# A change to a kernel

A Trainium2 kernel in Tile for eight cores. Each change is traced through the code before it is run; then its result is given, and at the end why.

## The inputs

From the reference program:

~~~python
D_MODEL = 1024
BATCH = 1
SEQ = 2048
DEPTH = 2
GRID_W = 64
CTX_LEN = 256
N_MIXERS = 2
N_A = (DEPTH + 1) // 2
N_B = DEPTH // 2
N_HEADS = 8
NOPE_DIM = 128
ROPE_DIM = 64
V_DIM = 128
Q_LORA = 384
KV_LORA = 256
ATTN_W = N_HEADS * V_DIM
MLA_IN = Q_LORA + KV_LORA + ROPE_DIM + ATTN_W
ROPE_BASE = 10000.0
Q_BLOCK = 128
CONV_W = D_MODEL
CONV_K = 31
CONV_PAD = CONV_K // 2
EPS = 1e-6
kernel_name = "hybrid_mla_conformer_prefix_dit"
_drawn_inputs = setup_float32
def setup_float32(seed: int = 0) -> dict:
    key = jax.random.key(0)
    ks = iter(jax.random.split(key, 32))
    f32 = jnp.float32
    def nrm(shape, scale):
        return jax.random.normal(next(ks), shape, f32) * scale
    d = D_MODEL
    return {
        "x": nrm((BATCH, SEQ, d), 1.0),
        "c": nrm((BATCH, d), 1.0),
        "ctx": nrm((BATCH, CTX_LEN, d), 1.0),
        "c_ctx": nrm((d,), 1.0),
        "w_mod": nrm((DEPTH, d, 3 * d), 0.3 * d ** -0.5),
        "b_mod": nrm((DEPTH, 3 * d), 0.01),
        "g_pre": 1.0 + nrm((DEPTH, d), 0.02),
        "g_post": 1.0 + nrm((DEPTH, d), 0.02),
        "mla_w_in": nrm((N_A, d, MLA_IN), d ** -0.5),
        "mla_g_q": 1.0 + nrm((N_A, Q_LORA), 0.02),
        "mla_w_uq": nrm((N_A, Q_LORA, N_HEADS * (NOPE_DIM + ROPE_DIM)), Q_LORA ** -0.5),
        "mla_g_kv": 1.0 + nrm((N_A, KV_LORA), 0.02),
        "mla_w_ukv": nrm((N_A, KV_LORA, N_HEADS * (NOPE_DIM + V_DIM)), KV_LORA ** -0.5),
        "mla_w_o": nrm((N_A, ATTN_W, d), ATTN_W ** -0.5),
        "cv_w_in": nrm((N_B, d, 3 * CONV_W), d ** -0.5),
        "cv_w_dw": nrm((N_B, CONV_K, 1, CONV_W), CONV_K ** -0.5),
        "cv_b_dw": nrm((N_B, CONV_W), 0.01),
        "cv_g_ln": 1.0 + nrm((N_B, CONV_W), 0.02),
        "cv_b_ln": nrm((N_B, CONV_W), 0.01),
        "cv_w_o": nrm((N_B, CONV_W, d), CONV_W ** -0.5),
    }
def setup_float32(seed=0):
    import zlib
    import numpy as np
    out = dict(_drawn_inputs(seed))
    spreads = {}
    factors = {'ctx': 5.01,
     'c_ctx': 3.106,
     'b_mod': 3.262,
     'g_pre': 8.0,
     'g_post': 8.0,
     'mla_g_q': 8.0,
     'mla_g_kv': 8.0,
     'cv_b_dw': 46.778,
     'cv_g_ln': 35.909,
     'cv_b_ln': 64.0}
    for name, (base, spread) in spreads.items():
        noise = np.random.default_rng([zlib.crc32(name.encode()), seed]).standard_normal(out[name].shape)
        drawn = base * np.exp(spread * noise) if base else spread * noise
        out[name] = __import__('jax').numpy.asarray(drawn.astype(out[name].dtype))
    for name, factor in factors.items():
        out[name] = (out[name] * factor).astype(out[name].dtype)
    return out
def setup_inputs():
    return {k: jnp.asarray(v).astype(jnp.bfloat16) for k, v in setup_float32(0).items()}
~~~

## The kernel

This version passes the check below.

~~~python
import math
import numpy as np
import concourse.bass as bass
from concourse import mybir
ACT = mybir.ActivationFunctionType
ALU = mybir.AluOpType
AX = mybir.AxisListType
BF = mybir.dt.bfloat16
F16 = mybir.dt.float16
F32 = mybir.dt.float32
CORES = ("core_a", "core_b", "hbm")
GROUPS = [list(range(8))]
EPS = 1e-6
NT = 320
def input_shard_spec():
    return {
        "ctx": (None, CORES, None),
        "w_mod": (None, None, CORES),
        "b_mod": (None, CORES),
        "mla_w_uq": (None, None, CORES),
        "mla_w_ukv": (None, None, CORES),
    }
def _rope_tables():
    half = 32
    freqs = (1.0 / (10000.0 ** (np.arange(0, half, 2, dtype=np.float32) / half))).astype(np.float32)
    t = np.arange(2048)
    rows = (t // 64).astype(np.float32)
    cols = (t % 64).astype(np.float32)
    ar = rows[None, :] * freqs[:, None]
    ac = cols[None, :] * freqs[:, None]
    cos = np.concatenate([np.cos(ar), np.cos(ar), np.cos(ac), np.cos(ac)], 0)
    sin = np.concatenate([-np.sin(ar), np.sin(ar), -np.sin(ac), np.sin(ac)], 0)
    return np.concatenate([cos, sin], 0).astype(np.float16)
def kernel(tc, ins, outs):
    nc = tc.nc
    tq_np = _rope_tables()
    tk_np = np.zeros((8, 128, 288), np.float16)
    for r in range(8):
        tk_np[r, :, 0:256] = tq_np[:, 256 * r:256 * r + 256]
        tk_np[r, 0:64, 256:288] = 1.0
    mask_np = np.ones((8, 128, 32), np.float16)
    mask_np[0, :, 0:16] = 0.0
    mask_np[7, :, 16:32] = 0.0
    e_np = (np.arange(128)[:, None] % 64 == np.arange(128)[None, :] % 64).astype(np.float16)
    i32_np = (0.5 * (np.arange(128)[:, None] % 32 == np.arange(32)[None, :])).astype(np.float16)
    eye_np = np.eye(128, dtype=np.float16)
    tq_d = nc.inline_tensor((tq_np.astype(np.float32) / math.sqrt(192.0)).astype(np.float16), name="ropeq")
    tk_d = nc.inline_tensor(tk_np, name="ropek")
    mask_d = nc.inline_tensor(mask_np, name="halomask")
    e_d = nc.inline_tensor(e_np, name="foldmat")
    i32_d = nc.inline_tensor(i32_np, name="eyestack")
    eye_d = nc.inline_tensor(eye_np, name="eye16")
    u_dram = nc.dram_tensor("u_scratch", [1024, 288], F16, kind="Internal")
    wd_dram = nc.dram_tensor("wd_scratch", [1024, 32], BF, kind="Internal")
    pool_cm = tc.sbuf_pool(name="sb", bufs=1)
    psum_cm = tc.psum_pool(name="ps", bufs=1)
    with pool_cm as sb, psum_cm as ps:
        cur = [0]
        def alloc(shape, dt, name, at=None):
            n = mybir.dt.size(dt)
            for s in shape[1:]:
                n *= s
            n = (n + 31) // 32 * 32
            if at is None:
                off = cur[0]
                cur[0] += n
            else:
                off = at[0]
                at[0] += n
            return sb.tile(shape, dt, name=name, offset=off)
        banks = [ps.tile([128, 512], F32, name=f"bank{i}") for i in range(8)]
        ident = alloc([128, 128], F16, "ident")
        identb = alloc([128, 128], BF, "identb")
        ones = alloc([128, 128], BF, "ones")
        emat = alloc([128, 128], F16, "emat")
        i32m = alloc([128, 32], F16, "i32m")
        maskt = alloc([128, 32], F16, "maskt")
        eps = alloc([128, 1], F32, "eps")
        vecs = alloc([128, 56], F32, "vecs")
        mall0 = alloc([128, 8, 6], F32, "mall0")
        mall1 = alloc([128, 8, 4], F32, "mall1")
        msend0 = alloc([128, 6], F32, "msend0")
        msend1 = alloc([128, 4], F32, "msend1")
        coef = alloc([128, 64], F32, "coef")
        gp1 = alloc([1, 1024], BF, "gp1")
        gg1bc = alloc([128, 1024], F16, "gg1bc")
        xT = alloc([128, 8, NT], BF, "xT")
        sg = alloc([128, 8, 288], F16, "sg")
        wo = alloc([128, 8, 1024], BF, "wo")
        cwo = alloc([128, 8, 1024], BF, "cwo")
        r_x = [cur[0] - 16384]
        xin2 = alloc([128, 3, 1024], BF, "xin2", r_x)
        wc = alloc([128, 256, 32], F16, "wc")
        osend = alloc([128, 8, 288], F16, "osend")
        ot = alloc([128, 8, 288], F16, "ot")
        small = alloc([128, 64], F32, "small")
        sxx = alloc([128, 288], F32, "sxx")
        r1 = [cur[0]]
        win = alloc([128, 8, 704], BF, "win", r1)
        wm0 = alloc([128, 8, 384], BF, "wm0", r1)
        wm1 = alloc([128, 8, 384], BF, "wm1", r1)
        wkr = alloc([128, 8, 128], BF, "wkr", r1)
        r1b = [cur[0]]
        cwin = alloc([128, 8, 2048], BF, "cwin", r1b)
        r1g = [max(r1[0], r1b[0])]
        r1h = [r1g[0]]
        wing = alloc([128, 8, 1024], BF, "wing", r1g)
        cwing = alloc([128, 8, 1024], BF, "cwing", r1h)
        r1_end = r1g[0]
        r2_start = r1_end
        r2 = [r2_start]
        kvall = alloc([128, 3, 8, 288], F16, "kvall", r2)
        cqall = alloc([128, 3, 8, 256], F16, "cqall", r2)
        h = alloc([128, 8, NT], F16, "h", r2)
        wd = alloc([32, 1024], BF, "wd", r2)
        wdT = alloc([128, 8, 32], BF, "wdT", r2)
        wv = alloc([128, 8, 4, 8], BF, "wv", r2)
        r2f = [r2[0]]
        xin = alloc([128, 3, 1024], BF, "xin", r2f)
        vrow = alloc([56, 128], BF, "vrow", r2f)
        xn = alloc([128, 3, 1024], F16, "xn", r2f)
        cvec = alloc([128, 2, 8], BF, "cvec", r2f)
        csil = alloc([128, 8, 2], F16, "csil", r2f)
        csig = alloc([128, 2, 8], F32, "csig", r2f)
        bmt = alloc([1, 2, 384], BF, "bmt", r2f)
        rs0 = alloc([128, NT], F16, "rs0", r2f)
        lnt = alloc([128, NT], F32, "lnt", r2f)
        lsq = alloc([128, 5, 288], BF, "lsq", r2f)
        rsq = alloc([128, 2, 288], F16, "rsq", r2f)
        kvsend = alloc([128, 3, 288], F16, "kvsend", r2f)
        cqsend = alloc([128, 3, 256], F16, "cqsend", r2f)
        tk = alloc([128, 288], F16, "tk", r2f)
        abk = alloc([128, 288], F16, "abk", r2f)
        r2b = [r2[0]]
        ab = alloc([128, 512], F16, "ab", r2b)
        pt_ = [alloc([128, 2304], F16, f"p{i}", r2b) for i in range(2)]
        ptr = [alloc([128, 18, 128], F16, f"ptr{i}", r2b) for i in range(3)]
        on = [alloc([128, 128], F16, f"on{i}", r2b) for i in range(2)]
        mx = [alloc([128, 8], F32, f"mx{i}", r2b) for i in range(4)]
        r2a = [max(r2f[0], r2b[0])]
        uq = alloc([128, 3, 256], BF, "uq", r2a)
        ukv = alloc([128, 2, 256], BF, "ukv", r2a)
        qn = alloc([128, 2048], F16, "qn", r2a)
        qr = alloc([128, 2048], F16, "qr", r2a)
        kn = alloc([128, 2304], F16, "kn", r2a)
        v = alloc([128, 18, 129], F16, "v", r2a)
        tq = alloc([128, 2048], F16, "tq", r2a)
        r2c = [r2_start]
        og = alloc([128, 8, 288], F16, "og", r2c)
        yg = alloc([128, 8, 288], F16, "yg", r2c)
        ysq = alloc([128, 4, 288], BF, "ysq", r2c)
        yg2 = alloc([128, 4, 288], BF, "yg2", r2c)
        xy = alloc([128, 4, 288], BF, "xy", r2c)
        x1 = alloc([128, 8, 288], F16, "x1", r2c)
        h1 = alloc([128, 8, 288], F16, "h1", r2c)
        rsy = alloc([128, 288], F16, "rsy", r2c)
        rs1 = alloc([128, 288], F16, "rs1", r2c)
        lny = alloc([128, 288], F32, "lny", r2c)
        s1t = alloc([128, 288], F32, "s1t", r2c)
        x1tok = alloc([128, 2, 1024], F16, "x1tok", r2c)
        usb = alloc([128, 8, 288], F16, "usb", r2c)
        usig = alloc([128, 2, 288], F16, "usig", r2c)
        ush = alloc([128, 3, 4, 264], F16, "ush", r2c)
        gs = alloc([128, 8, 256], F16, "gs", r2c)
        cT = alloc([128, 8, 256], F16, "cT", r2c)
        csq = alloc([128, 8, 256], BF, "csq", r2c)
        mu = alloc([128, 256], F32, "mu", r2c)
        mu16 = alloc([128, 256], F16, "mu16", r2c)
        var = alloc([128, 256], F32, "var", r2c)
        rl = alloc([128, 256], F16, "rl", r2c)
        z = alloc([128, 8, 256], F16, "z", r2c)
        dg = alloc([128, 8, 128], BF, "dg", r2c)
        yf = alloc([128, 2, 1024], F16, "yf", r2c)
        outsb = alloc([128, 2, 1024], BF, "outsb", r2c)
        r2d = [r1[0] * 0 + cur[0]]
        every = [alloc([128, 8, 1024], BF, f"every{t}", r2d) for t in range(2)]
        E_ = mybir.EngineType
        order_cm = tc.manual_schedule(engines={E_.PE, E_.DVE, E_.Activation, E_.SP, E_.Pool})
        with order_cm:
            pid = nc.sync.partition_id()
            xd = ins["x"][0]
            nc.scalar.preload_act_table_set("silu_and_others")
            nc.sync.dma_start(out=xin[:, 0, :], in_=xd[bass.ds(pid * 256, 128), :])
            nc.sync.dma_start(out=xin[:, 1, :], in_=xd[bass.ds(pid * 256 + 128, 128), :])
            nc.scalar.dma_start(out=cvec[:, 0, :], in_=ins["c"][0].rearrange("(p k) -> p k", p=128))
            nc.scalar.dma_start(out=cvec[:, 1, :], in_=ins["c_ctx"].rearrange("(p k) -> p k", p=128))
            nc.scalar.dma_start(out=xin[32:64, 2, :], in_=ins["ctx"][0])
            nc.sync.dma_start(out=xin[0:16, 2, :], in_=xd[bass.ds((pid * 256 + 2032) % 2048, 16), :])
            nc.sync.dma_start(out=xin[16:32, 2, :], in_=xd[bass.ds((pid * 256 + 256) % 2048, 16), :])
            nc.sync.dma_start(out=wm0[:], in_=ins["w_mod"][0].rearrange("(p k) n -> p k n", p=128))
            nc.scalar.dma_start(out=ident[:], in_=eye_d[:, :])
            nc.gpsimd.dma_start(out=vrow[0:8, :], in_=ins["g_pre"][0].rearrange("(k n) -> k n", n=128))
            nc.gpsimd.dma_start(out=bmt[:], in_=ins["b_mod"][:, :].unsqueeze(0))
            for i, ap in enumerate([ins["g_pre"][1], ins["g_post"][0], ins["cv_b_dw"][0], ins["cv_g_ln"][0], ins["cv_b_ln"][0]]):
                nc.gpsimd.dma_start(out=vrow[8 * i + 8:8 * i + 16, :], in_=ap.rearrange("(k n) -> k n", n=128))
            nc.gpsimd.dma_start(out=vrow[48:51, :], in_=ins["mla_g_q"][0].rearrange("(k n) -> k n", n=128))
            nc.gpsimd.dma_start(out=vrow[51:53, :], in_=ins["mla_g_kv"][0].rearrange("(k n) -> k n", n=128))
            nc.vector.memset(ones[:], 1.0)
            nc.vector.memset(eps[:], EPS)
            nc.vector.memset(small[:, 0:3], 1024.0)
            nc.vector.memset(v[:, :, 128:129], 1.0)
            nc.vector.memset(wdT[:], 0.0)
            nc.vector.memset(osend[:, 0, 0:16], 0.0)
            nc.vector.memset(osend[:, 7, 16:32], 0.0)
            w = ins["mla_w_in"][0].rearrange("(k p) n -> p k n", p=128)
            nc.sync.dma_start(out=win[:, 0:4, :], in_=w[:, 0:4, 0:704])
            nc.sync.dma_start(out=tk[:], in_=tk_d[bass.ds(pid, 1), :, :].rearrange("o p n -> p (o n)"))
            nc.sync.dma_start(out=emat[:], in_=e_d[:, :])
            nc.scalar.activation(csil[:].rearrange("p k s -> p s k"), cvec[:], ACT.Silu)
            nc.scalar.preload_act_table_set("natural_log_exp_and_others")
            mps = banks[7]
            def modulation(l, wm, ns):
                for i in range(3):
                    o = mps[:, i * 2:i * 2 + ns]
                    for k in range(8):
                        nc.tensor.matmul(o, lhsT=wm[:, k, 128 * i:128 * i + 128], rhs=csil[:, k, 0:ns], start=k == 0, stop=False)
                    nc.tensor.matmul(o, lhsT=bmt[0:1, l, 128 * i:128 * i + 128], rhs=ones[0:1, 0:ns], start=False, stop=True)
            def gather(dst, src, pattern):
                with tc.collective(replica_groups=GROUPS, shared_outs=[dst], sems=1) as cc:
                    (recv,) = cc.sems
                    inc = cc.remote_dma_broadcast_einops(dst, src, remote_sem=recv, repeat=pattern)
                    cc.wait_inc(recv, inc, acquire=[dst])
            def rstd(out, src, tmp, n):
                nc.scalar.activation(tmp, src, ACT.Ln, bias=eps[0:tmp.shape[0], :], scale=1.0 / n)
                nc.scalar.activation(out, tmp, ACT.Exp, scale=-0.5)
            nc.scalar.activation(xn[:, 0, :].bitcast(BF), xin[:, 0, :], ACT.Square, accum_out=small[:, 0:1])
            nc.vector.tensor_copy(identb[:], ident[:])
            nc.vector.tensor_tensor_reduce(xn[:, 1, :].bitcast(BF), xin[:, 1, :], xin[:, 1, :], 1.0, 0.0, ALU.mult, ALU.add, small[:, 1:2])
            nc.scalar.activation(xn[0:64, 2, :].bitcast(BF), xin[0:64, 2, :], ACT.Square, accum_out=small[0:64, 2:3])
            rstd(small[:, 8:11], small[:, 0:3], small[:, 4:7], 1024)
            modulation(0, wm0, 2)
            nc.vector.tensor_copy(msend0[:], mps[:, 0:6])
            for t in range(3):
                np_ = 128 if t < 2 else 64
                nc.vector.tensor_scalar(xn[0:np_, t, :], xin[0:np_, t, :], small[0:np_, 8 + t:9 + t], None, op0=ALU.mult)
            gather(mall0[:], msend0[:], "R p f -> S p R f")
            nc.gpsimd.memset(win[0:1, 4, 0:1], 0.0)
            nc.sync.dma_start(out=win[:, 4:8, :], in_=w[:, 4:8, 0:704])
            nc.sync.dma_start(out=uq[:, :, 0:192], in_=ins["mla_w_uq"][0].rearrange("(k p) n -> p k n", p=128))
            nc.sync.dma_start(out=ukv[:], in_=ins["mla_w_ukv"][0].rearrange("(k p) n -> p k n", p=128))
            nc.sync.dma_start(out=wing[:, :, 0:512], in_=w[:, :, 704:1216])
            nc.sync.dma_start(out=tq[:], in_=tq_d[:, :])
            vps = banks[6][:].bitcast(BF)
            nc.tensor.transpose(vps[:, 0:8], vrow[0:8, :], identb[0:8, 0:8])
            nc.vector.tensor_copy(vecs[:, 0:8], vps[:, 0:8])
            G_PRE0, G_PRE1, G_POST0, B_DW, G_LN, B_LN = (vecs[:, 8 * i:8 * i + 8] for i in range(6))
            g_q = vecs[:, 48:51]
            g_kv = vecs[:, 51:53]
            m0 = mall0[:].rearrange("p r (i s) -> p (r i) s", s=2)
            a_x, a_c, gg0, a1 = (coef[:, 8 * i:8 * i + 8] for i in range(4))
            nc.vector.scalar_tensor_tensor(a_x, m0[:, 8:16, 0], 1.0, G_PRE0, op0=ALU.add, op1=ALU.mult)
            nc.vector.scalar_tensor_tensor(a_c, m0[:, 8:16, 1], 1.0, G_PRE0, op0=ALU.add, op1=ALU.mult)
            side = banks[4][:].bitcast(F16)[:, 0:512].rearrange("p (k n) -> p k n", n=64)
            for k in range(8):
                ks = slice(128 * k, 128 * k + 128)
                nc.tensor.transpose(side[:, k, :], xn[0:64, 2, ks], ident[0:64, 0:64])
            for k in range(8):
                bk = banks[k % 4][:].bitcast(F16)
                ks = slice(128 * k, 128 * k + 128)
                nc.tensor.transpose(bk[:, 0:128], xn[:, 0, ks], ident[:])
                nc.tensor.transpose(bk[:, 128:256], xn[:, 1, ks], ident[:])
                nc.vector.tensor_scalar(h[:, k, 32:288], bk[:, 0:256], a_x[:, k:k + 1], m0[:, k, 0:1], op0=ALU.mult, op1=ALU.add)
                nc.scalar.activation(h[:, k, 288:320], side[:, k, 32:64], ACT.Identity, bias=m0[:, k, 1:2], scale=a_c[:, k:k + 1])
            nc.vector.tensor_tensor(h[:, :, 0:32], side[:, :, 0:32], a_x.unsqueeze(2).to_broadcast([128, 8, 32]), op=ALU.mult)
            nc.vector.tensor_tensor(h[:, :, 0:32], h[:, :, 0:32], m0[:, 0:8, 0].unsqueeze(2).to_broadcast([128, 8, 32]), op=ALU.add)
            def rotate(eng, wt, s0, d0):
                src = wt[:, :, s0:s0 + 64].rearrange("p k (a b i) -> p k a b i", a=2, b=2)
                dst = wt[:, :, d0:d0 + 64].rearrange("p k (a b i) -> p k a b i", a=2, b=2)
                return src, dst
            nc.vector.tensor_copy(wkr[:, :, 0:64], win[:, :, 640:704])
            src = win[:, :, 640:704].rearrange("p k (a b i) -> p k a b i", a=2, b=2)
            dst = wkr[:, :, 64:128].rearrange("p k (a b i) -> p k a b i", a=2, b=2)
            for b in range(2):
                nc.vector.tensor_copy(dst[:, :, :, b, :], src[:, :, :, 1 - b, :])
            kvps = [banks[6][:, 0:288], banks[5][:, 0:288]]
            krps = banks[4][:, 0:288]
            sk = banks[7][:, 0:288]
            cqps = [banks[1][:, 0:256], banks[1][:, 256:512], banks[2][:, 0:256]]
            for k in range(8):
                for j in range(2):
                    nc.tensor.matmul(kvps[j], lhsT=win[:, k, 384 + 128 * j:512 + 128 * j], rhs=h[:, k, 32:320], start=k == 0, stop=k == 7)
            for j in range(2):
                nc.scalar.activation(lsq[:, j, :], kvps[j], ACT.Square)
            for k in range(8):
                nc.tensor.matmul(krps, lhsT=wkr[:, k, :], rhs=h[:, k, 32:320], start=k == 0, stop=k == 7)
            for j in range(2):
                nc.tensor.matmul(sk, lhsT=ones[:], rhs=lsq[:, j, :], start=j == 0, stop=j == 1)
            nc.vector.tensor_tensor(abk[:], krps, tk[:], op=ALU.mult)
            rstd(rsq[:, 0, :], sk, lnt[:, 0:288], 256)
            vps = banks[3][:].bitcast(BF)
            nc.tensor.transpose(vps[:, 608:661], vrow[0:53, :], identb[0:53, 0:53])
            nc.vector.tensor_copy(vecs[:, 8:53], vps[:, 616:661])
            for j in range(2):
                nc.vector.scalar_tensor_tensor(kvsend[:, j, :], kvps[j], g_kv[:, j:j + 1], rsq[:, 0, :], op0=ALU.mult, op1=ALU.mult)
            nc.tensor.matmul(banks[0][:, 0:288], lhsT=emat[:], rhs=abk[:], start=True, stop=True)
            nc.scalar.copy(kvsend[:, 2, :], banks[0][:, 0:288])
            gather(kvall[:], kvsend[:], "R p c f -> S p c R f")
            for j in range(3):
                for k in range(8):
                    nc.tensor.matmul(cqps[j], lhsT=win[:, k, 128 * j:128 * j + 128], rhs=h[:, k, 32:288], start=k == 0, stop=k == 7)
                nc.scalar.activation(lsq[:, 2 + j, 0:256], cqps[j], ACT.Square)
            sq_ = banks[3][:, 0:256]
            def gate_mm(m):
                gp = banks[4 + m % 4][:, 0:288]
                for k in range(8):
                    nc.tensor.matmul(gp, lhsT=wing[:, k, 128 * m:128 * m + 128], rhs=h[:, k, 0:288], start=k == 0, stop=k == 7)
                return gp
            def gate_act(m):
                nc.scalar.activation(sg[:, m, :], banks[4 + m % 4][:, 0:288], ACT.Silu)
            gate_mm(0)
            for j in range(3):
                nc.tensor.matmul(sq_, lhsT=ones[:], rhs=lsq[:, 2 + j, 0:256], start=j == 0, stop=j == 2)
            rstd(rsq[:, 1, 0:256], sq_, lnt[:, 0:256], 384)
            for j in range(3):
                nc.vector.scalar_tensor_tensor(cqsend[:, j, :], cqps[j], g_q[:, j:j + 1], rsq[:, 1, 0:256], op0=ALU.mult, op1=ALU.mult)
            src = uq[:, :, 128:192].rearrange("p k (a b i) -> p k a b i", a=2, b=2)
            dst = uq[:, :, 192:256].rearrange("p k (a b i) -> p k a b i", a=2, b=2)
            gather(cqall[:], cqsend[:], "R p c f -> S p c R f")
            for ap in [wm1[0:1, 0, 0:1], wing[0:1, 0, 512:513]]:
                nc.gpsimd.memset(ap, 0.0)
            for b in range(2):
                nc.vector.tensor_copy(dst[:, :, :, b, :], src[:, :, :, 1 - b, :])
            nc.sync.dma_start(out=wm1[:], in_=ins["w_mod"][1].rearrange("(p k) n -> p k n", p=128))
            nc.sync.dma_start(out=wing[:, :, 512:1024], in_=w[:, :, 1216:1728])
            nc.sync.dma_start(out=i32m[:], in_=i32_d[:, :])
            nc.sync.dma_start(out=wd[0:31, :], in_=ins["cv_w_dw"][0, :, 0, :])
            nc.sync.dma_start(out=gp1[:], in_=ins["g_post"][1:2, :])
            nc.sync.dma_start(out=maskt[:], in_=mask_d[bass.ds(pid, 1), :, :].rearrange("o p n -> p (o n)"))
            for m in range(1, 4):
                gate_mm(m)
                gate_act(m - 1)
            gate_act(3)
            nc.scalar.preload_act_table_set("natural_log_exp_and_others")
            nc.vector.tensor_tensor(gg0, m0[:, 16:24, 0], G_POST0, op=ALU.mult)
            SC = 1.0 / math.sqrt(192.0)
            kv_f = kvall[:].rearrange("p c r f -> p c (r f)")
            cq_f = cqall[:].rearrange("p c r f -> p c (r f)")
            kchunks = [(0, 512), (512, 512), (1024, 512), (1536, 512), (2048, 256)]
            for i, (c0, n) in enumerate(kchunks):
                bk = banks[i % 4][:, 0:n]
                for c in range(2):
                    nc.tensor.matmul(bk, lhsT=ukv[:, c, 0:128], rhs=kv_f[:, c, c0:c0 + n], start=c == 0, stop=c == 1)
                nc.scalar.copy(kn[:, c0:c0 + n], bk)
            for i in range(5):
                bk = banks[4 + i % 4]
                nt_ = 4 if i < 4 else 2
                for j in range(nt_):
                    t0 = (4 * i + j) * 128
                    for c in range(2):
                        nc.tensor.matmul(bk[:, 128 * j:128 * j + 128], lhsT=kv_f[:, c, t0:t0 + 128], rhs=ukv[:, c, 128:256], start=c == 0, stop=c == 1)
                nc.vector.tensor_copy(v[:, 4 * i:4 * i + nt_, 0:128], bk[:, 0:128 * nt_].rearrange("p (t n) -> p t n", n=128))
            def queries(i, bks):
                c0 = 512 * i
                for c in range(3):
                    nc.tensor.matmul(bks[0][:], lhsT=uq[:, c, 0:128], rhs=cq_f[:, c, c0:c0 + 512], start=c == 0, stop=c == 2)
                nc.scalar.activation(qn[:, c0:c0 + 512], bks[0][:], ACT.Copy, scale=SC)
                for c in range(3):
                    nc.tensor.matmul(bks[1][:], lhsT=uq[:, c, 128:256], rhs=cq_f[:, c, c0:c0 + 512], start=c == 0, stop=c == 2)
                nc.vector.tensor_tensor(qr[:, c0:c0 + 512], bks[1][:], tq[:, c0:c0 + 512], op=ALU.mult)
            queries(0, [banks[5], banks[6]])
            kr = kv_f[:, 2, :]
            cw = ins["cv_w_in"][0].rearrange("(k p) n -> p k n", p=128)
            wow = ins["mla_w_o"][0].rearrange("(k p) n -> p k n", p=128)
            obank = banks[7]
            otp = obank[:].bitcast(F16)[:, 512:640]
            ring = [0]
            def chunk(i, j, use):
                c0, n = kchunks[j]
                bk = banks[ring[0] % 7]
                ring[0] += 1
                use.append(bk)
                qs = slice(128 * i, 128 * i + 128)
                nc.tensor.matmul(bk[:, 0:n], lhsT=qn[:, qs], rhs=kn[:, c0:c0 + n], start=True, stop=False)
                nc.tensor.matmul(bk[:, 0:n], lhsT=qr[:, qs], rhs=kr[:, c0:c0 + n], start=False, stop=True)
                nc.vector.reduce_max(mx[i % 4][:, j:j + 1], bk[:, 0:n], axis=AX.X)
            def values(i, c_lo, c_hi):
                pt = ptr[i % 3]
                for c in range(c_lo, c_hi):
                    nc.tensor.matmul(obank[:, 0:129], lhsT=pt[:, c, :], rhs=v[:, c, :], start=c == 0, stop=c == 17)
                if c_hi == 18:
                    m = mx[i % 4]
                    m = mx[i % 4]
                    nc.vector.reciprocal(m[:, 6:7], obank[:, 128:129])
                    nc.vector.tensor_scalar(on[i % 2][:], obank[:, 0:128], m[:, 6:7], None, op0=ALU.mult)
            def turn(t):
                nc.tensor.transpose(otp, on[t % 2][:], ident[:])
                r, o = t // 2, 32 + 128 * (t % 2)
                nc.vector.tensor_copy(osend[:, r, o:o + 128], otp)
                if t % 2 == 1 and r < 7:
                    nc.gpsimd.tensor_copy(osend[:, r + 1, 0:16], osend[:, r, 272:288])
                if t % 2 == 0 and r > 0:
                    nc.gpsimd.tensor_copy(osend[:, r - 1, 16:32], osend[:, r, 32:48])
            def head(i):
                use = []
                chunk(i, 0, use)
                chunk(i, 1, use)
                if i >= 3:
                    values(i - 3, 0, 9)
                chunk(i, 2, use)
                if i >= 3:
                    values(i - 3, 9, 18)
                chunk(i, 3, use)
                chunk(i, 4, use)
                m = mx[i % 4]
                nc.vector.tensor_reduce(m[:, 5:6], m[:, 0:5], AX.X, ALU.max, negate=True)
                if i >= 3:
                    turn(i - 3)
                return use
            def softmax(i, use):
                p = pt_[i % 2]
                for (c0, n), bk in zip(kchunks, use):
                    nc.scalar.activation(p[:, c0:c0 + n], bk[:, 0:n], ACT.Exp, bias=mx[i % 4][:, 5:6])
                if i < 15:
                    nc.sync.dma_start_transpose(out=ptr[i % 3][:], in_=p[:])
                    nc.sync.dma_start(out=cwin[:, i // 2, 1024 * (i % 2):1024 * (i % 2) + 1024], in_=cw[:, i // 2, 1024 * (i % 2):1024 * (i % 2) + 1024])
                    if i % 2 == 1:
                        nc.sync.dma_start(out=wo[:, i // 2, :], in_=wow[:, i // 2, :])
            def ring_pair():
                ring[0] += 2
                return [banks[(ring[0] - 2) % 7], banks[(ring[0] - 1) % 7]]
            def side_work():
                modulation(1, wm1, 1)
                nc.vector.tensor_copy(msend1[:, 0:3], mps[:, 0:6].rearrange("p (i s) -> p i s", s=2)[:, :, 0])
                nc.vector.memset(msend1[:, 3:4], 0.0)
                wps = obank[:].bitcast(BF)
                for m in range(8):
                    nc.tensor.transpose(wps[:, m * 32:m * 32 + 31], wd[0:31, 128 * m:128 * m + 128], identb[0:31, 0:31])
                nc.vector.tensor_copy(wdT[:, :, 0:31], wps[:, 0:256].rearrange("p (m t) -> p m t", t=32)[:, :, 0:31])
                nc.gpsimd.dma_start(out=wd_dram[:, :].rearrange("(m p) t -> p m t", p=128), in_=wdT[:])
                for s in range(4):
                    for g in range(4):
                        nc.gpsimd.dma_start(out=wv[32 * s:32 * s + 32, :, g, :], in_=wd_dram[:, 8 * s:8 * s + 8].rearrange("(m g c) j -> g c m j", g=4, c=32)[g])
                nc.gpsimd.tensor_tensor(
                    wc[:],
                    i32m[:].unsqueeze(1).to_broadcast([128, 256, 32]),
                    wv[:].rearrange("p m g j -> p (m g j)").unsqueeze(2).to_broadcast([128, 256, 32]),
                    op=ALU.mult,
                )
            for i in range(16):
                use = head(i)
                if i < 3:
                    queries(i + 1, ring_pair())
                if i == 1:
                    side_work()
                softmax(i, use)
            nc.sync.dma_start(out=cwin[:, 7, 1024:2048], in_=cw[:, 7, 1024:2048])
            nc.sync.dma_start(out=wo[:, 7, :], in_=wow[:, 7, :])
            nc.sync.dma_start(out=xin2[:, 0:2, :], in_=xd[bass.ds(pid * 256, 256), :].rearrange("(t p) n -> p t n", p=128))
            nc.sync.dma_start(out=xin2[0:16, 2, :], in_=xd[bass.ds((pid * 256 + 2032) % 2048, 16), :])
            nc.sync.dma_start(out=xin2[16:32, 2, :], in_=xd[bass.ds((pid * 256 + 256) % 2048, 16), :])
            def flip(j):
                c0, n = kchunks[j]
                bk = banks[ring[0] % 7][:].bitcast(F16)
                ring[0] += 1
                for c in range(n // 128):
                    nc.tensor.transpose(bk[:, 128 * c:128 * c + 128], pt_[1][:, c0 + 128 * c:c0 + 128 * c + 128], ident[:])
                nc.vector.tensor_copy(ptr[15 % 3][:, c0 // 128:(c0 + n) // 128, :], bk[:, 0:n].rearrange("p (c q) -> p c q", q=128))
            def gate_late(m):
                gp = banks[ring[0] % 7][:, 0:288]
                ring[0] += 1
                for k in range(8):
                    nc.tensor.matmul(gp, lhsT=wing[:, k, 128 * m:128 * m + 128], rhs=h[:, k, 0:288], start=k == 0, stop=k == 7)
                nc.scalar.activation(sg[:, m, :], gp, ACT.Silu)
            values(13, 0, 18)
            flip(0)
            turn(13)
            flip(1)
            gate_late(4)
            flip(2)
            flip(3)
            flip(4)
            values(14, 0, 18)
            turn(14)
            values(15, 0, 18)
            gate_late(5)
            turn(15)
            gate_late(6)
            gate_late(7)
            nc.scalar.preload_act_table_set("natural_log_exp_and_others")
            for t in range(3):
                np_ = 128 if t < 2 else 32
                xb = banks[t][:].bitcast(BF)
                for k in range(8):
                    nc.tensor.transpose(xb[:, k * np_:(k + 1) * np_], xin2[0:np_, t, 128 * k:128 * k + 128], identb[0:np_, 0:np_])
                pv = xb[:, 0:8 * np_].rearrange("p (k n) -> p k n", k=8)
                if t < 2:
                    nc.vector.tensor_copy(xT[:, :, 32 + 128 * t:160 + 128 * t], pv)
                else:
                    nc.vector.tensor_copy(xT[:, :, 0:32], pv)
            sq8 = pt_[0][:].bitcast(BF).rearrange("p (k n) -> p k n", k=8)
            for k in range(8):
                nc.scalar.activation(sq8[:, k, :], xT[:, k, 0:288], ACT.Square)
                nc.tensor.matmul(banks[3][:, 0:288], lhsT=ones[:], rhs=sq8[:, k, :], start=k == 0, stop=k == 7)
            nc.vector.tensor_copy(sxx[:], banks[3][:, 0:288])
            with tc.collective(replica_groups=GROUPS, shared_outs=[ot[:], mall1[:]], sems=2) as cc:
                ra, rb = cc.sems
                ia = cc.remote_dma_broadcast_einops(ot[:], osend[:], remote_sem=ra, rearrange="R p S f -> S p R f")
                ib = cc.remote_dma_broadcast_einops(mall1[:], msend1[:], remote_sem=rb, repeat="R p f -> S p R f")
                cc.wait_inc(ra, ia, acquire=[ot[:]])
                cc.wait_inc(rb, ib, acquire=[mall1[:]])
            nc.gpsimd.memset(cwing[0:1, 0, 0:1], 0.0)
            nc.gpsimd.memset(cwo[0:1, 0, 0:1], 0.0)
            nc.sync.dma_start(out=cwing[:], in_=cw[:, :, 2048:3072])
            nc.sync.dma_start(out=cwo[:], in_=ins["cv_w_o"][0].rearrange("(k p) n -> p k n", p=128))
            for k in range(8):
                nc.vector.tensor_tensor(og[:, k, :], ot[:, k, :], sg[:, k, :], op=ALU.mult)
            sy, sxy, syy = (banks[i][:, 0:288] for i in (5, 6, 7))
            def y_mm(ms, k):
                for m in ms:
                    nc.tensor.matmul(banks[m % 5][:, 0:288], lhsT=wo[:, k, 128 * m:128 * m + 128], rhs=og[:, k, :], start=k == 0, stop=k == 7)
            def y_out(m):
                yp = banks[m % 5][:, 0:288]
                nc.scalar.activation(ysq[:, m % 4, :], yp, ACT.Square)
                nc.vector.tensor_scalar(yg[:, m, :], yp, gg0[:, m:m + 1], None, op0=ALU.mult)
                nc.scalar.activation(yg2[:, m % 4, :], yg[:, m, :], ACT.Square)
                nc.vector.tensor_tensor(xy[:, m % 4, :], yg[:, m, :], xT[:, m, 0:288], op=ALU.mult)
            def y_sum(m):
                for o, t in ((sy, ysq), (sxy, xy), (syy, yg2)):
                    nc.tensor.matmul(o, lhsT=ones[:], rhs=t[:, m % 4, :], start=m == 0, stop=m == 7)
            for k in range(8):
                y_mm((0, 1, 2), k)
            for m in range(3):
                y_out(m)
            for m in range(3, 8):
                for k in range(8):
                    y_mm((m,), k)
                y_out(m)
                y_sum(m - 3)
            for m in range(5, 8):
                y_sum(m)
            rstd(rsy[:], sy, lny[:], 1024)
            m1 = mall1[:, :, 0:3]
            m1c = coef[:, 40:64]
            nc.vector.tensor_copy(m1c.rearrange("p (r i) -> p r i", i=3), m1)
            nc.vector.scalar_tensor_tensor(a1, m1c[:, 8:16], 1.0, G_PRE1, op0=ALU.add, op1=ALU.mult)
            gcol = m1c[:, 16:24]
            for k in range(8):
                nc.gpsimd.tensor_scalar(dg[:, k, :], identb[:], gcol[:, k:k + 1], None, op0=ALU.mult)
            nc.vector.tensor_tensor(s1t[:], syy, rsy[:], op=ALU.mult)
            nc.vector.scalar_tensor_tensor(s1t[:], sxy, 2.0, s1t[:], op0=ALU.mult, op1=ALU.add)
            nc.vector.tensor_tensor(s1t[:], s1t[:], rsy[:], op=ALU.mult)
            nc.vector.tensor_tensor(s1t[:], s1t[:], sxx[:], op=ALU.add)
            nc.vector.tensor_scalar(s1t[:], s1t[:], 0.0, None, op0=ALU.max)
            rstd(rs1[:], s1t[:], lny[:], 1024)
            nc.scalar.preload_act_table_set("silu_and_others")
            def x1_step(k):
                nc.vector.tensor_tensor(yg[:, k, :], yg[:, k, :], rsy[:], op=ALU.mult)
                nc.vector.tensor_tensor(x1[:, k, :], yg[:, k, :], xT[:, k, 0:288], op=ALU.add)
            def h1_step(k):
                nc.vector.tensor_tensor(og[:, k, :], x1[:, k, :], rs1[:], op=ALU.mult)
                nc.vector.tensor_scalar(h1[:, k, :], og[:, k, :], a1[:, k:k + 1], m1c[:, k:k + 1], op0=ALU.mult, op1=ALU.add)
                nc.gpsimd.tensor_tensor(h1[:, k, 0:32], h1[:, k, 0:32], maskt[:], op=ALU.mult)
            for k in range(3):
                x1_step(k)
            for k in range(8):
                h1_step(k)
                if k < 5:
                    x1_step(k + 3)
            for k in range(8):
                nc.tensor.matmul(banks[6 + k // 4][:, 128 * (k % 4):128 * (k % 4) + 128], lhsT=ones[:], rhs=dg[:, k, :], start=True, stop=True)
            for i in range(2):
                nc.tensor.matmul(banks[4 + i][:], lhsT=ones[0:1, :], rhs=gp1[0:1, 512 * i:512 * i + 512], start=True, stop=True)
                nc.scalar.copy(gg1bc[:, 512 * i:512 * i + 512], banks[6 + i][:])
            def ba_mm(m, k):
                nc.tensor.matmul(banks[2 * (m % 2)][:, 0:288], lhsT=cwin[:, k, 1024 + 128 * m:1152 + 128 * m], rhs=h1[:, k, :], start=k == 0, stop=k == 7)
                nc.tensor.matmul(banks[2 * (m % 2) + 1][:, 0:288], lhsT=cwin[:, k, 128 * m:128 * m + 128], rhs=h1[:, k, :], start=k == 0, stop=k == 7)
            def ba_out(m):
                b1 = banks[2 * (m % 2)][:, 0:288]
                b0 = banks[2 * (m % 2) + 1][:, 0:288]
                th = usig[:, m % 2, :]
                nc.scalar.activation(th, b1, ACT.Tanh, scale=0.5)
                nc.vector.scalar_tensor_tensor(usb[:, m, 16:272], th[:, 32:288], 1.0, b0[:, 32:288], op0=ALU.add, op1=ALU.mult)
                nc.vector.scalar_tensor_tensor(usb[:, m, 0:16], th[:, 0:16], 1.0, b0[:, 0:16], op0=ALU.add, op1=ALU.mult)
                nc.vector.scalar_tensor_tensor(usb[:, m, 272:288], th[:, 16:32], 1.0, b0[:, 16:32], op0=ALU.add, op1=ALU.mult)
                dr = u_dram[128 * m:128 * m + 128, :]
                nc.sync.dma_start(out=dr, in_=usb[:, m, :])
                for s in range(4):
                    nc.sync.dma_start(out=ush[32 * s:32 * s + 32, m % 3, :, 0:263], in_=dr.rearrange("(g c) n -> c g n", c=32)[:, :, 8 * s + 1:8 * s + 264])
            def conv(m):
                cp = banks[4][:, 0:256]
                for j in range(8):
                    for g in range(4):
                        nc.tensor.matmul(cp[32 * g:32 * g + 32, :], lhsT=wc[:, (m * 4 + g) * 8 + j, :], rhs=ush[:, m % 3, g, j:j + 256], start=j == 0, stop=j == 7, tile_position=(0, 32 * g))
                nc.scalar.activation(cT[:, m, :], cp, ACT.Identity, bias=B_DW[:, m:m + 1])
                nc.scalar.activation(csq[:, m, :], cp, ACT.Square, bias=B_DW[:, m:m + 1])
            def ln_sum(m):
                nc.tensor.matmul(banks[6][:, 0:256], lhsT=ones[:], rhs=cT[:, m, :], start=m == 0, stop=m == 7)
                nc.tensor.matmul(banks[7][:, 0:256], lhsT=ones[:], rhs=csq[:, m, :], start=m == 0, stop=m == 7)
            def g_mm(m):
                b2 = banks[m % 4][:, 0:256]
                for k in range(8):
                    nc.tensor.matmul(b2, lhsT=cwing[:, k, 128 * m:128 * m + 128], rhs=h1[:, k, 32:288], start=k == 0, stop=k == 7)
            def g_out(m):
                nc.scalar.activation(gs[:, m, :], banks[m % 4][:, 0:256], ACT.Silu)
            for k in range(8):
                ba_mm(0, k)
                ba_mm(1, k)
            ba_out(0)
            ba_out(1)
            for i in range(2):
                nc.vector.tensor_tensor(gg1bc[:, 512 * i:512 * i + 512], banks[4 + i][:], gg1bc[:, 512 * i:512 * i + 512], op=ALU.mult)
            for t in range(2):
                tp = banks[5][:].bitcast(F16)
                for k in range(8):
                    nc.tensor.transpose(tp[:, 128 * k:128 * k + 128], x1[:, k, 32 + 128 * t:160 + 128 * t], ident[:])
                nc.vector.tensor_copy(x1tok[:, t, :], tp)
            for m in range(2, 8):
                for k in range(8):
                    ba_mm(m, k)
                ba_out(m)
                conv(m - 2)
                if m >= 3:
                    ln_sum(m - 3)
            g_mm(0)
            g_mm(1)
            g_out(0)
            g_out(1)
            ln_sum(5)
            conv(6)
            g_mm(2)
            g_mm(3)
            g_out(2)
            g_out(3)
            ln_sum(6)
            nc.scalar.preload_act_table_set("natural_log_exp_and_others")
            conv(7)
            g_mm(4)
            ln_sum(7)
            for m in range(5, 8):
                g_mm(m)
            nc.vector.tensor_scalar(mu[:], banks[6][:, 0:256], 1.0 / 1024, None, op0=ALU.mult)
            nc.vector.tensor_tensor(var[:], mu[:], mu[:], op=ALU.mult)
            nc.vector.scalar_tensor_tensor(var[:], banks[7][:, 0:256], 1.0 / 1024, var[:], op0=ALU.mult, op1=ALU.subtract)
            nc.vector.tensor_scalar(var[:], var[:], 0.0, None, op0=ALU.max)
            nc.scalar.activation(var[:], var[:], ACT.Ln, bias=eps[:])
            nc.scalar.activation(rl[:], var[:], ACT.Exp, scale=-0.5)
            nc.vector.tensor_copy(mu16[:], mu[:])
            for m in range(8):
                nc.vector.tensor_tensor(cT[:, m, :], cT[:, m, :], mu16[:], op=ALU.subtract)
            for m in range(4, 8):
                g_out(m)
            for m in range(8):
                nc.vector.tensor_tensor(cT[:, m, :], cT[:, m, :], rl[:], op=ALU.mult)
                nc.scalar.activation(z[:, m, :], cT[:, m, :], ACT.Silu, bias=B_LN[:, m:m + 1], scale=G_LN[:, m:m + 1])
                if m >= 1:
                    nc.vector.tensor_tensor(z[:, m - 1, :], z[:, m - 1, :], gs[:, m - 1, :], op=ALU.mult)
            nc.vector.tensor_tensor(z[:, 7, :], z[:, 7, :], gs[:, 7, :], op=ALU.mult)
            nc.scalar.preload_act_table_set("natural_log_exp_and_others")
            for t in range(2):
                for k in range(8):
                    for i in range(2):
                        nc.tensor.matmul(banks[4 + 2 * t + i][:], lhsT=z[:, k, 128 * t:128 * t + 128], rhs=cwo[:, k, 512 * i:512 * i + 512], start=k == 0, stop=k == 7)
            for t in range(2):
                st = small[:, 16 + 8 * t:24 + 8 * t]
                for i in range(2):
                    nc.scalar.activation(yf[:, t, 512 * i:512 * i + 512].bitcast(BF), banks[4 + 2 * t + i][:], ACT.Square, accum_out=st[:, i:i + 1])
                nc.vector.tensor_tensor(st[:, 2:3], st[:, 0:1], st[:, 1:2], op=ALU.add)
                rstd(st[:, 3:4], st[:, 2:3], st[:, 4:5], 1024)
                for i in range(2):
                    sl = slice(512 * i, 512 * i + 512)
                    nc.vector.scalar_tensor_tensor(yf[:, t, sl], banks[4 + 2 * t + i][:], st[:, 3:4], gg1bc[:, sl], op0=ALU.mult, op1=ALU.mult)
                    nc.vector.tensor_tensor(outsb[:, t, sl], yf[:, t, sl], x1tok[:, t, sl], op=ALU.add)
                gather(every[t][:], outsb[:, t, :], "R p f -> S p R f")
                nc.sync.dma_start(out=outs[0][0].rearrange("(r t p) f -> p r t f", p=128, t=2)[:, :, t, :], in_=every[t][:])
~~~

## The check

Each version is built for the chip and then run in the instruction-level simulator with its race detector on. The run must end, and the outputs must be finite and agree with the reference within bounds. A version can fail by a data race, a semaphore race, a deadlock, NaN or inf, wrong values, a read of memory that it has not written, or a refusal by the build. The simulator fills memory that was never written with NaN and refuses most reads of bytes that still belong to an earlier tile. Tile gives a tile its slot at its first write; tiles of one tag take their slots in the order in which the code first writes them, while other ready work may be reordered; a deadlock over slots is found when the kernel is built. The race detector takes semaphore waits and drains, with what follows from them, as order. Queue order serves between TensorE's matmuls and transposes, except in the row-tile case below; on another engine it does not order a compute instruction's write after an earlier compute instruction's read, whatever the distance. It also counts as data races, when nothing orders them, two engines on one PSUM bank and 32-partition quadrant, reads included; two matmuls from different row tiles of one tiling mode into one bank and quadrant; and two Pool instructions in which different Q7 cores both read or both write the same 16 partitions, the cores being counted from each operand's start partition. A wait on an engine's compute instruction covers its earlier compute instructions. Most reads of SBUF or PSUM bytes last written under another tensor's name are refused, padding included.

## Change 1, to the kernel above

~~~diff
--- before.py
+++ after.py
@@ -2,6 +2,8 @@
 import numpy as np
 import concourse.bass as bass
 from concourse import mybir
+from concourse.libnrt import PhysicalAddress
+from concourse.replica_groups import get_dma_mask_from_physical, logical_to_physical_core_id
 ACT = mybir.ActivationFunctionType
 ALU = mybir.AluOpType
 AX = mybir.AxisListType
@@ -20,6 +22,8 @@
         "mla_w_uq": (None, None, CORES),
         "mla_w_ukv": (None, None, CORES),
     }
+def phys_of(logical, node):
+    return PhysicalAddress.from_phys(logical_to_physical_core_id(logical, node), node_id=node)
 def _rope_tables():
     half = 32
     freqs = (1.0 / (10000.0 ** (np.arange(0, half, 2, dtype=np.float32) / half))).astype(np.float32)
@@ -650,15 +654,33 @@
                 for k in range(8):
                     for i in range(2):
                         nc.tensor.matmul(banks[4 + 2 * t + i][:], lhsT=z[:, k, 128 * t:128 * t + 128], rhs=cwo[:, k, 512 * i:512 * i + 512], start=k == 0, stop=k == 7)
-            for t in range(2):
-                st = small[:, 16 + 8 * t:24 + 8 * t]
-                for i in range(2):
-                    nc.scalar.activation(yf[:, t, 512 * i:512 * i + 512].bitcast(BF), banks[4 + 2 * t + i][:], ACT.Square, accum_out=st[:, i:i + 1])
-                nc.vector.tensor_tensor(st[:, 2:3], st[:, 0:1], st[:, 1:2], op=ALU.add)
-                rstd(st[:, 3:4], st[:, 2:3], st[:, 4:5], 1024)
-                for i in range(2):
-                    sl = slice(512 * i, 512 * i + 512)
-                    nc.vector.scalar_tensor_tensor(yf[:, t, sl], banks[4 + 2 * t + i][:], st[:, 3:4], gg1bc[:, sl], op0=ALU.mult, op1=ALU.mult)
-                    nc.vector.tensor_tensor(outsb[:, t, sl], yf[:, t, sl], x1tok[:, t, sl], op=ALU.add)
-                gather(every[t][:], outsb[:, t, :], "R p f -> S p R f")
-                nc.sync.dma_start(out=outs[0][0].rearrange("(r t p) f -> p r t f", p=128, t=2)[:, :, t, :], in_=every[t][:])
+            P2P = mybir.EngineType.Pool
+            with tc.collective(replica_groups=GROUPS, shared_outs=[every[0][:], every[1][:]], sems=2) as cc:
+                for t in range(2):
+                    st = small[:, 16 + 8 * t:24 + 8 * t]
+                    for i in range(2):
+                        nc.scalar.activation(yf[:, t, 512 * i:512 * i + 512].bitcast(BF), banks[4 + 2 * t + i][:], ACT.Square, accum_out=st[:, i:i + 1])
+                    nc.vector.tensor_tensor(st[:, 2:3], st[:, 0:1], st[:, 1:2], op=ALU.add)
+                    rstd(st[:, 3:4], st[:, 2:3], st[:, 4:5], 1024)
+                    for i in range(2):
+                        sl = slice(512 * i, 512 * i + 512)
+                        nc.vector.scalar_tensor_tensor(yf[:, t, sl], banks[4 + 2 * t + i][:], st[:, 3:4], gg1bc[:, sl], op0=ALU.mult, op1=ALU.mult)
+                        nc.vector.tensor_tensor(outsb[:, t, sl], yf[:, t, sl], x1tok[:, t, sl], op=ALU.add)
+                    for arm in tc.SwitchCoreId([P2P], n=128):
+                        rank = arm.logical % 8
+                        root = phys_of(arm.logical - rank, arm.node_id_4)
+                        cc.remote_dma(
+                            every[t][:, rank, :],
+                            outsb[:, t, :],
+                            remote_sem=cc.sems[t],
+                            pid=root.pnc,
+                            routing_id=root.rid,
+                            dma_engine_mask=get_dma_mask_from_physical(arm.pa.phys, root.phys),
+                        )
+                        if rank == 0:
+                            total = 0
+                            for r in range(8):
+                                total += bin(get_dma_mask_from_physical(phys_of(arm.logical + r, arm.node_id_4).phys, root.phys)).count("1")
+                            cc.wait_inc(cc.sems[t], total, acquire=[every[t][:]])
+                    with tc.If(pid == 0):
+                        nc.sync.dma_start(out=outs[0][0].rearrange("(r t p) f -> p r t f", p=128, t=2)[:, :, t, :], in_=every[t][:])
~~~

### Trace

1. The diff, hunk by hunk.
 - Imports add `PhysicalAddress`, `get_dma_mask_from_physical` and `logical_to_physical_core_id`. They touch no buffer.
 - `phys_of(logical, node)` is a build-time helper that returns an address.
 - The last loop over `t` changes. Two calls of `gather(every[t][:], outsb[:, t, :], ...)`, each its own collective with `sems=1`, become one collective with `shared_outs=[every[0][:], every[1][:]]` and `sems=2`.
 - Inside it, the arithmetic on `small`, `yf`, `outsb`, `gg1bc`, `x1tok` and banks 4 to 7 is the same text, indented.
 - A 128-arm `tc.SwitchCoreId([P2P], n=128)` on Pool issues one `cc.remote_dma` per core to a root. Only the `rank == 0` arm waits.
 - The store to `outs[0][0]` moves under `tc.If(pid == 0)`.

2. Arithmetic. For t=0, `st = small[:, 16:24]`. The squares read banks 4 and 5 with sums into columns 16 and 17, the add writes column 18, and `rstd` writes column 20 and then column 19. For t=1 the columns are 24 to 28 and the banks 6 and 7. Column 19 is written by ACT before DVE reads it, and Tile sets that wait. The square output goes to `yf` viewed as BF and is then overwritten by the DVE product; each write precedes the next use. PE finished all four banks in the loop before, and `g_mm` and `ln_sum` are earlier. Nothing new overlaps here, because the lines themselves are unchanged.

3. Shapes of the send. `every[t]` is [128, 8, 1024] BF. `every[t][:, rank, :]` is [128, 1024], and `outsb[:, t, :]` is [128, 1024]. The dtypes agree, so there is no cast. Rank 0 writes bytes 0 to 2047 of a row, rank 3 bytes 6144 to 8191, rank 7 bytes 14336 to 16383. The eight blocks are disjoint and fill the 16384 bytes of `every[t]` on the root. No two senders meet in a byte.

4. The root. For arm.logical = 0, rank is 0 and the root is logical 0. For 5, rank is 5 and the root is again logical 0. For 127, rank is 7 and the root is logical 120. `arm.logical - rank` is always the first of an aligned group of eight, which agrees with `GROUPS = [list(range(8))]`. The remote address is that of the same tile on the peer; all cores run one program, so `every[t]` has one offset everywhere.

5. The semaphore count. Does the wait match the increments? Each sender takes the mask `get_dma_mask_from_physical(arm.pa.phys, root.phys)`. The waiter adds the ones in `get_dma_mask_from_physical(phys_of(arm.logical + r, ...).phys, root.phys)` for r = 0 to 7, which are the same eight masks, since `arm.logical + r` is the sender of rank r when the waiter has rank 0. The Trainium skill's DMA page says each participating engine's last descriptor adds one after that engine's data. With one increment per engine in the mask, the sum is what arrives when all eight blocks have landed. The self-send of rank 0 is in both the sends and the sum. How `remote_dma` posts its increments is not printed, but the formula is consistent with that rule.

6. Could increments from t=0 and t=1 meet in one wait? t=0 uses `cc.sems[0]` and t=1 uses `cc.sems[1]`. A fast core may send t=1 before a slow one sends t=0; the counts stay apart. Each wait is for the full total of its own semaphore, so no partial value can satisfy it. On ranks 1 to 7 neither semaphore is incremented or waited on. No semaphore race is visible.

7. Deadlock. On the root, Pool sends its own t=0 block and then waits. Peers' t=0 sends depend on their own ACT and DVE work and on the root being ready to receive, and not on a root's later instruction. Peers do not wait in their arms for the blocks, so they go on to t=1. On the root, t=1 arithmetic runs on ACT and DVE while Pool waits, and Pool's second switch follows. There is no cycle. Does the code after the switch need Pool on the other engines? Only SP's store does, and it waits forward.

8. Readiness of the destination. `every` takes 32768 bytes from `cur[0]`, where `win` and `cwin` lie. `cwin` is last read by `ba_mm(7, 7)`, well before `z`. The collective opens with both tiles in `shared_outs`, so each core's ready signal must follow its reads of `cwin`. It opens once for both halves, which is earlier than the former second gather, but `every[1]` is not used before. The root's early write hazard closes as for the old gather. How `remote_dma` inside a switch arm awaits that signal is not printed.

9. The store on the root. `cc.wait_inc(cc.sems[t], total, acquire=[every[t][:]])` in the rank-0 arm stands before `nc.sync.dma_start(... in_=every[t][:])`. The acquire makes the landed data a Pool-ordered write that SP must follow. The arm that waits and the branch that reads run on the same core if `pid == 0` is rank 0, and `pid` is the value by which rows were split (`pid * 256`) and by which `r` in the output layout was numbered. Rank r's rows go to `every[t][:, r, :]`, and the store places r at 256r + 128t + p. The row order is right: r=7, t=1, p=127 gives 2047.

10. `pid` lives on SP through `nc.sync.partition_id()`, and the only instruction under `tc.If` is an SP DMA. The test runs on SP. Blocks inside `tc.manual_schedule` stay in program order here; the printed code shows nothing that refuses them inside a collective.

11. Transposes near remote writes. The Trainium skill's page on hangs warns about crossbar transposes beside remote writes. The last `dma_start_transpose` is for i=14, whose `ptr[2]` was read by `values(14, 0, 18)` before `ot` was even exchanged. No transpose is in flight here on the root or on a peer, since every peer needed all `osend` pieces to go on.

12. The other cores' output. Cores 1 to 7 now write nothing to `outs[0]`. Is that a fault? Formerly all eight wrote the whole output. If the check reads one result, from core 0 or a shared tensor, the store is complete: t=0 and t=1 cover 2048 rows. If it read each core's own copy, seven would be unwritten NaN. No printed line gives an output split or says which copy is compared; `input_shard_spec` speaks of inputs only. This remains the largest open point.

13. Source lifetime. `outsb[:, 0, :]` is read by the t=0 send while t=1 writes `outsb[:, 1, :]`; the byte ranges differ. Nothing rewrites `outsb` afterwards.

14. Weighing. No printed line yields a race, a cycle, a shape error or a wrong row. The riskiest new access is SP's read of `every[t]` on core 0, which is closed by the `wait_inc` with a total summed over the same eight masks. The remaining risks are the unwritten copies on cores 1 to 7 and builder limits on switch arms inside a collective, neither settled by printed lines. The forecast is a pass, with moderate confidence.

Verdict before the run: it passes the check (chance of passing: 62 in 100).

### Result

The version passed the check.

## Why change 1 passed

A near version read memory that it had not written, or went out of bounds:

~~~text
concourse.bass_interp.WorkerFailure: Worker process crashed during simulation: 3 (exit code 1), 5 (exit code 1), 8 (exit code 1)
Worker 3 raised RuntimeError: Attempt to read data for sbuf tensor every0_206 (id: 101) accessed memory that's potentially conflicting with
- cwin_137 (line 74, id: 35)
(The other workers' errors are in this exception's `raised`, and on stderr.)
~~~

From that version to this one:

~~~diff
--- before.py
+++ after.py
@@ -683,3 +683,4 @@
                                 total += bin(get_dma_mask_from_physical(phys_of(arm.logical + r, arm.node_id_4).phys, root.phys)).count("1")
                             cc.wait_inc(cc.sems[t], total, acquire=[every[t][:]])
-                    nc.sync.dma_start(out=outs[0][0].rearrange("(r t p) f -> p r t f", p=128, t=2)[:, :, t, :], in_=every[t][:])
+                    with tc.If(pid == 0):
+                        nc.sync.dma_start(out=outs[0][0].rearrange("(r t p) f -> p r t f", p=128, t=2)[:, :, t, :], in_=every[t][:])
~~~

All eight blocks now go to one root. In each aligned group of eight, `every[t][:, rank, :]` is written by sender `rank` on the `rank == 0` core only; the other seven cores receive nothing in `every[t]`.

There `every[0]` and `every[1]` still hold the bytes of `cwin`: the pair starts at `cur[0]`, as `cwin` does, and its 16384 + 16384 bytes per partition cover the 32768 of `cwin`. An unguarded store would read them. The near version did: its message names `every0_206` against `cwin_137` and reports workers 3, 5 and 8. The only differing lines are `with tc.If(pid == 0):` and the store indented under it, so that guard prevents the read. The deciding rule is the checker's: most reads of SBUF or PSUM bytes last written under another tensor's name are refused, this store's among them.

A semaphore wait alone does not help. `cc.wait_inc` stands in the root's arm, but after the join its total is padded up on the other cores, so a reader there would be let through to bytes that nobody sent. In the earlier kernel `gather(every[t][:], ...)` filled `every[t]` on all eight cores, which protected the same store.

On the root, the eight masks summed into `total` are those of the eight senders, and `acquire=[every[t][:]]` holds SP's read until they arrive.

On a chip. No chip run of this version is shown, and a pass in the simulator leaves that open.

The trace in hindsight. The forecast was right. Steps 3, 5 and 9 decided it: eight disjoint blocks, a matching total, a read behind the acquire. The trace never said that the guard keeps seven cores from reading `cwin` bytes; step 12 weighed only their missing output.

Step 6 is false in "neither semaphore is incremented": the join pads ranks 1 to 7 up to the root's total. It is false too in "or waited on": the end of the kernel waits for every announced count, on those ranks as well. Step 7 is false in "Pool sends its own t=0 block and then waits" and "while Pool waits": `cc.wait_inc` executes nothing and holds no engine. For the same reason step 1 is false in "Only the `rank == 0` arm waits": the `cc.wait_inc` in that arm only announces a count. Step 9 is false in "a Pool-ordered write": the later read itself waits for the count.

Steps 5, 8 and 12 rested on unprinted lines. The pass settles step 12: core 0's store is enough for the check. It also settles the builder limits of step 14.

To carry over. When an exchange that filled a buffer on every core is changed to fill it on one root, check that each later read of that buffer runs on the root only, since a padded wait lets the other cores through to stale bytes.
